# A change to a kernel

A Trainium2 kernel in raw Bass. Each change is traced through the code before it is run; then its result is given, and at the end why.

## The inputs

From the reference program:

~~~python
D_MODEL = 1024
BATCH = 1
SEQ = 1024
DEPTH = 1
MIX_WIDTH = D_MODEL
SB_HEADS = 8
SB_HEAD_DIM = 64
SB_WIDTH = SB_HEADS * SB_HEAD_DIM
SB_SCALE = SB_HEAD_DIM ** -0.5
MLA_HEADS = 4
QK_NOPE = 128
QK_ROPE = 64
V_DIM = 128
Q_LORA = 256
KV_LORA = 128
MLA_WIDTH = MLA_HEADS * V_DIM
MLA_SCALE = (QK_NOPE + QK_ROPE) ** -0.5
ROPE_BASE = 10000.0
IN_COLS = 3 * SB_WIDTH + Q_LORA + KV_LORA + QK_ROPE
D_FF = 4 * D_MODEL
BLOCK_Q = 128
NORM_EPS = 1e-6
_first_inputs = first_inputs
_narrow_inputs = first_inputs
MEM_LEN = 256
BRANCH_WIDTH = 512
N_BRANCHES = 5
GDN_HEADS = 4
GDN_HEAD_DIM = 128
GDN_CONV = 4
GDN_CHUNK = 64
CONF_WIDTH = 31
SWA_Q_HEADS = 8
SWA_KV_HEADS = 2
SWA_HEAD_DIM = 64
WINDOW = 128
REL_BUCKETS = 32
REL_MAX_DIST = 128
LRU_BLOCKS = 8
LRU_BLOCK_W = BRANCH_WIDTH // LRU_BLOCKS
LRU_CONV = 4
LRU_C = 8.0
XATTN_HEADS = 4
XATTN_HEAD_DIM = BRANCH_WIDTH // XATTN_HEADS
IN_COLS_2 = sum(SPLIT_SIZES)
_first_inputs_2 = second_inputs
def setup_inputs(seed=0):
    out = dict(first_inputs(seed))
    for name, value in second_inputs(seed + 1).items():
        if name != "x":
            out[name + "_2"] = value
    return out
def setup_inputs(seed=0):
    import zlib
    import numpy as np
    out = dict(_drawn_inputs(seed))
    spreads = {}
    factors = {'g_pre_2': 3.256,
     'g_post_2': 6.338,
     'b_in_2': 7.649,
     'a_log_2': 3.627,
     'a_dt_bias_2': 2.75,
     'a_norm_g_2': 26.596,
     'b_dw_b_2': 2.77,
     'b_ln_g_2': 29.917,
     'b_ln_b_2': 32.864,
     'c_sinks_2': 200.0,
     'rel_bias_2': 200.0,
     'd_conv_b_2': 62.376,
     'd_w_a_2': 64.0,
     'd_b_a_2': 64.0,
     'd_w_x_2': 64.0,
     'd_b_x_2': 42.896,
     'd_lambda_2': 56.408,
     'g_mem_2': 4.809,
     'd_conv_w_2': 8.0}
    for name, (base, spread) in spreads.items():
        noise = np.random.default_rng([zlib.crc32(name.encode()), seed]).standard_normal(out[name].shape)
        drawn = base * np.exp(spread * noise) if base else spread * noise
        out[name] = __import__('jax').numpy.asarray(drawn.astype(out[name].dtype))
    for name, factor in factors.items():
        out[name] = (out[name] * factor).astype(out[name].dtype)
    return out
~~~

## The kernel

This version passes the check below. Parts that the changes do not touch are left out, as marked.

~~~python
from collections import namedtuple
from contextlib import ExitStack, contextmanager
from math import pi
import numpy as np
import concourse.bass as bass
from concourse import mybir
F32 = mybir.dt.float32
I32 = mybir.dt.int32
F32R = mybir.dt.float32r
ALU = mybir.AluOpType
ACT = mybir.ActivationFunctionType
AX = mybir.AxisListType
P = 128
S = 1024
# ... lines 15 to 95 left out
class Mem:
# ... lines 97 to 111 left out
    def at(self, name, column, dtype, *shape):
        t = self.nc.alloc_sbuf_tensor_at(f"{name}_{self.nc.next_id()}", [P] + list(shape), dtype,
                                         offset=self.base + 4 * column)
        return t[(slice(None),) * (len(shape) + 1)]
    def c(self, at, w=P):
        return self.const[:, at:at + w]
    def p(self, name, k=0, w=1):
        at = PAR[name][0] + k
# ... lines 120 to 128 left out
    def take_split(self, name, *shape):
        n = int(np.prod(shape))
        self.top += -self.top % 8
        parts = [self.at(f"{name}_{part}", self.top + j * n, F32R, *shape) for j, part in enumerate(("hi", "lo"))]
# ... lines 133 to 137 left out
def phase(nc, *names):
    at = nc.next_id()
    sems = [nc.alloc_semaphore(f"{n}_{at}") for n in names]
# ... lines 141 to 144 left out
def three_passes(pe, out, w, x, first, last):
    pe.matmul(out, w.hi, x.hi, start=first, stop=False)
# ... lines 147 to 163 left out
        at = next(turn[2], None)
# ... lines 165 to 168 left out
class Rounds:
    def __init__(self, start, pace):
# ... lines 171 to 174 left out
        self.at = [start]
        for _, _, _, c0 in self.rounds:
# ... lines 177 to 188 left out
    def steps(self, u):
        _, g, kb, c0 = self.rounds[u]
# ... lines 191 to 199 left out
HALF_TILES = tuple(range(T_AZ, T_AZ + 5))
FeedUnit = namedtuple("FeedUnit", "kind tile half slot")
class Feed:
    def __init__(self):
# ... lines 204 to 207 left out
        for first in range(4, DC, 2):
            self.slots += [("o", first), ("o", first + 1)]
            at = len(self.slots) - 2
            self.units += [FeedUnit("o", first + t, h, at + t) for h in range(2) for t in range(2)]
# ... lines 212 to 240 left out
    def index(self, kind, tile, half):
        return next(n for n, u in enumerate(self.units) if (u.kind, u.tile, u.half) == (kind, tile, half))
# ... lines 243 to 246 left out
def first_block(nc, m, d):
# ... lines 248 to 253 left out
    first = [(0, 0), (1, 0), (0, 1), (1, 1)]
    units = first + [(j, h) for j in range(2, N_IN1) for h in range(2)]
# ... lines 256 to 355 left out
    first_o = [next(j for _, j, half, _ in ff.units if half == h) for h in range(2)]
    last_o = [[j for kind, j, half, _ in ff.units if (kind, half) == ("o", h)][-1] for h in range(2)]
# ... lines 358 to 363 left out
    def squares_added(n):
        seen = [h for _, _, h, _ in ff.units[:n]]
        return n - len(set(seen))
    def square_used(n):
        _, j, h, _ = ff.units[n]
# ... lines 369 to 372 left out
    with phase(nc, "params_in", "consts_in", "levels_in", "x_a", "x_b", "x_c", "x_d", "x_e", "x_f", "pos_in", "reduced", "sines", "signed", "tables_out",
# ... lines 374 to 410 left out
        held = [j for j, (kind, _) in enumerate(FRONT) if kind != "low" or j == FRONT.index(("low", 3))]
# ... lines 412 to 416 left out
        def _(sp):
# ... lines 418 to 491 left out
            def residual():
                for n, (_, j, h, _) in enumerate(ff.units[:2 * DC]):
# ... lines 494 to 521 left out
        def _(pe):
# ... lines 523 to 779 left out
        def _(act):
# ... lines 781 to 955 left out
            def hidden_units():
                for n, (kind, j, h, _) in enumerate(ff.units):
# ... lines 958 to 969 left out
            def mlp_sums():
                for n, (_, j, h, _) in enumerate(ff.units[:2 * DC]):
# ... lines 972 to 983 left out
            def mlp_highs():
                for n, (_, j, h, _) in enumerate(ff.units[:2 * DC]):
# ... lines 986 to 1025 left out
        def _(pool):
# ... lines 1027 to 1073 left out
        def _(dve):
# ... lines 1075 to 1262 left out
            def adds():
                yield stream(0)
                dve.tensor_tensor(gains, m.p("final_g", 0, 8), m.p("pre_g", 0, 8), ALU.mult).then_inc(gains_ready, 1)
                for n, (kind, j, h, _) in enumerate(ff.units):
# ... lines 1267 to 1274 left out
            def hidden_units():
                for n, (kind, j, h, _) in enumerate(ff.units):
# ... lines 1277 to 1293 left out
            def mlp_sums():
                for n, (_, j, h, _) in enumerate(ff.units[:2 * DC]):
# ... lines 1296 to 1302 left out
            def mlp_lows():
                for n, (_, j, h, _) in enumerate(ff.units[:2 * DC]):
# ... lines 1305 to 1375 left out
class Stream:
    def __init__(self, order):
        self.slots, self.units = [], []
        for j in order:
# ... lines 1380 to 1382 left out
            else:
                self.slots.append(("in2", j) if j < N_IN2 else ("gate", EARLY_GATES[j - N_IN2]))
                first = 1 if j in HALF_TILES else 0
                for h in range(first, 2):
                    self.units.append(Unit("in2", j, h, len(self.slots) - 1, h == first))
        self.done_at = {u.slot: n + 1 for n, u in enumerate(self.units)}
        self.slots += [("gate", BRANCHES[0] * DC), ("gate", BRANCHES[0] * DC + 1)]
    def index(self, kind, tile, half=1):
        return next(n for n, u in enumerate(self.units) if (u.kind, u.tile, u.half) == (kind, tile, half))
# ... lines 1392 to 1411 left out
def mixer_phase(nc, m, d):
    st = Stream(IN2_ORDER)
# ... lines 1414 to 1419 left out
    def place(j):
# ... lines 1421 to 1428 left out
    sx, se, sw, sw2, sacc, sea = (m.take(NB * 4 + 4) for _ in range(6))
# ... lines 1430 to 1440 left out
    gw, bw, gd, lt, ltb, eg = (m.take(BW) for _ in range(6))
    rows = m.take(2, 3, BW)
    at, attn, qd, inv_t = m.take(2, BW), m.take(2, BW), m.take(2, BW), m.take(2, BW)
# ... lines 1444 to 1450 left out
    mx, nm, rs, ri, dk, es = (m.take(2, 4) for _ in range(6))
# ... lines 1452 to 1472 left out
    with phase(nc, "weights_a", "weights_b", "w_hi", "w_lo", "unit_done", "kept_act", "zeroed", "short_chain",
# ... lines 1474 to 1514 left out
        def tile_stored(j):
            return stores(place(j))
        @block.sync
        def _(sp):
# ... lines 1519 to 1655 left out
        def _(pe):
# ... lines 1657 to 1762 left out
            def inverse():
                for c in range(NB):
# ... lines 1765 to 1774 left out
                    for lvl in range(1, 7):
                        first, second = ib[lvl % 2], ib[1 - lvl % 2]
# ... lines 1777 to 1781 left out
                        by_halves(first, masked, inv, lvl == 6 or 7 * c + lvl == 1).then_inc(mid_done, 1)
# ... lines 1783 to 1785 left out
                        if lvl < 6:
                            by_halves(second, turned, mid, lvl == 6 or 7 * c + lvl == 1).then_inc(low_done, 1)
                        yield at_i[c] + LEVEL * (lvl - 1) + 4.1
                        by_halves(first, mid, turned, lvl == 6 or 7 * c + lvl == 1).then_inc(up_done, 1)
            def by_halves(to, left, right, whole):
                for h in range(4):
                    if whole:
                        mm = pe.matmul(to[:, h * P:(h + 1) * P], hd(left)[:, h], hd(right)[:, h], start=True, stop=True)
                        continue
                    for part in range(2):
                        rows = slice(64 * part, 64 * part + 64)
                        mm = pe.matmul(to[rows, h * P + 64 * part:h * P + 64 * part + 64], hd(left)[:, h, rows],
# ... lines 1798 to 1929 left out
        def _(act):
            run = Tables(act)
            def gemm():
# ... lines 1933 to 1939 left out
                for n, unit in enumerate(st.units):
# ... lines 1941 to 1946 left out
                    else:
                        j = unit.tile
                        shift = shift_of(j)
                        if j < N_CONV:
                            q = place(j)
# ... lines 1952 to 1962 left out
                        else:
                            q = place(j)
# ... lines 1965 to 2155 left out
        def _(pool):
# ... lines 2157 to 2161 left out
        def _(dve):
# ... lines 2163 to 2419 left out
                            dve.wait_ge(t_turned, w - 1)
                        scores = pb_flat.rearrange("p (i f) -> p i f", i=4)[:, :, 0:width]
                        if g is None:
                            dve.tensor_scalar(sc[:, s], scores, float(P) ** -0.5, None, ALU.mult).then_inc(s_kept, 1)
                        else:
                            dve.wait_ge(band_in, 128)
                            dve.scalar_tensor_tensor(sc[:, s, :, 0:width], scores, 64.0 ** -0.5, bias[:, 4 * g:4 * g + 4, 2 * P - width:2 * P],
                                                     ALU.mult, ALU.add).then_inc(s_kept, 1)
                        dve.wait_ge(s_kept, w + 1)
                        if w >= 2:
                            dve.wait_ge(p_ready, 4 * (w - 1))
                        dve.tensor_reduce(mx[:, s], sc[:, s, :, 0:width], AX.X, ALU.max).then_inc(max_done, 1)
                        dve.wait_ge(max_done, w + 1)
                        if g is not None:
                            dve.tensor_tensor(mx[:, s], mx[:, s], m.p("sinks", 4 * g, 4), ALU.max).then_inc(max_sink, 1)
                            dve.wait_ge(max_sink, 2 * n + g + 1)
                            dve.tensor_tensor(dk[:, s], m.p("sinks", 4 * g, 4), mx[:, s], ALU.subtract).then_inc(sink_diff, 1)
                        dve.tensor_scalar(nm[:, s], mx[:, s], -1.0, None, ALU.mult).then_inc(negated, 1)
            def conformer():
                for j in range(BT):
                    yield T_CONFORM + 14.0 + 2.5 * j
                    if j == 0:
                        dve.wait_ge(mean_done, 1)
                    dve.scalar_tensor_tensor(cy[:, j], pb_flat, -1.0 / BW, cy[:, j], ALU.mult, ALU.add).then_inc(centred, 1)
                for j in range(BT):
                    yield T_CONFORM + 33.0 + 1.3 * j
                    dve.wait_ge(conf_root, 1)
                    dve.scalar_tensor_tensor(cy[:, j], cy[:, j], m.p("b_ln_g", j), croot, ALU.mult, ALU.mult).then_inc(conf_scaled, 1)
            woven(prepare(), inverse(), scan(), windows(), band(), lru(), memory(), decay_rates(), conformer(), short_convs(),
                  long_convs())
GATE_PAIRS = [b * DC + t for b in BRANCHES for t in (0, 2, 4) if (b, t) != (BRANCHES[0], 0)]
N_PAIRS = len(GATE_PAIRS)
PRODUCTS = (("a11", "b11", 0), ("s2", "t2", 1), ("s1", "t1", 2), ("s3", "t3", 1), ("a12", "b21", 0), ("s4", "b22", 2), ("a22", "t4", 1))
# ... lines 2453 to 2458 stand in the diff
        self.slots, self.units, self.starts, self.at, self.tick = [], [], [], begin, tick
        self.product_tick = product_tick
        self.pair_at = [begin + p * N_PROD * product_tick for p in range(N_PAIRS + 1)]
        self.at = self.pair_at[-1]
        for b in BRANCHES:
            self.starts.append(self.at)
            for pair in range(DC // 2):
                tiles = [b * DC + 2 * pair, b * DC + 2 * pair + 1]
                self.slots.append(("br", tiles[0]))
                last = b == BRANCHES[-1] and pair == DC // 2 - 1
                for n, (t, h) in enumerate([(0, 0), (1, 0), (0, 1), (1, 1)] if last else [(0, 0), (0, 1), (1, 0), (1, 1)]):
                    self.add("br", tiles[t], h, n == 0, BT, t * BT)
        self.starts.append(self.at)
        for h in range(2):
            for j in range(DC):
                self.slots.append(("out", j))
                self.add("out", j, h, True, DC, 0)
        self.done_at = {u.slot: n + 1 for n, u in enumerate(self.units)}
    def add(self, kind, tile, half, begins, kc, at):
        self.units.append(MergeUnit(kind, tile, half, len(self.slots) - 1, begins, kc, at, self.at))
        self.at += self.tick * kc / DC
    def count(self, kind, n):
        return sum(u.kind == kind for u in self.units[:n])
    def index(self, kind, tile, half):
        return next(n for n, u in enumerate(self.units) if (u.kind, u.tile, u.half) == (kind, tile, half))
# ... lines 2484 to 2490 stand in the diff
    gate_bias = m.p("b_gate", 0, 40)
    merged, res = m.res, m.res
    raw, ws = m.raw, m.weights
    plain_tiles = (BRANCHES[0] * DC, BRANCHES[0] * DC + 1)
    all_products = N_PROD * N_PAIRS
    split_f, split_r = m.at("split_plain", A_SPLIT, F32, 2, DC, S), m.at("split_parts", A_SPLIT, F32R, 2, DC, S)
    t_f, t_r = m.at("t_plain", A_Y, F32, 4, 2, BT, HALF), m.at("t_parts", A_Y, F32R, 4, 2, BT, HALF)
    left_f = [m.at("left_even", A_RES + 7 * HALF, F32, 7, HALF), m.at("left_odd", A_RES, F32, 7, HALF)]
    left_r = [m.at("left_even_lo", A_RES + 7 * HALF, F32R, 7, HALF), m.at("left_odd_lo", A_RES, F32R, 7, HALF)]
    high_at = [A_WORK + HALF * n for n in (0, 1, 2, 3, 4, 5, 8, 9, 6, 7)]
    high = [m.at("left_high", at, F32R, HALF) for at in high_at]
    z_first = [m.at("z_even", A_RES + 14 * HALF, F32, S), m.at("z_odd", A_WORK + 10 * HALF, F32, S)]
    z_ring = m.at("z_later", A_Y, F32, 4, S)
    sums = m.at("partial_sums", A_T, F32, 3, HALF)
    gate_out = m.at("gate_out", A_T + 3 * HALF, F32, 3, HALF)
    sg_first, sg_ring = m.at("gate_first", A_Y + 4 * S, F32, 3, S), m.at("gate_in", A_T, F32, 3, S)
    slot_raw = [m.at("first_raw", A_RES + 8 * HALF, F32, S), m.at("second_raw", A_RES + 12 * HALF, F32, S)]
    slot_lo = [m.at("first_lo", A_RES + 8 * HALF, F32R, S), m.at("second_lo", A_RES + 12 * HALF, F32R, S)]
    slot_hi = [m.at("first_hi", A_RES + 10 * HALF, F32R, S), m.at("second_hi", A_RES + 14 * HALF, F32R, S)]
    turned = Split(m.at("merged_hi", A_Y, F32R, DC, S), m.at("merged_lo", A_Y + DC * S, F32R, DC, S))
    out = m.at("out", A_SPLIT, F32, DC, S)
    sq, total = m.at("squares", A_SPLIT + DC * S, F32, 2, HALF), m.at("total", A_SPLIT + DC * S + S, F32, 2, HALF)
    tiles_in = [b * DC + t for b in BRANCHES for t in range(DC)]
    last = BRANCHES[-1] * DC
    out_end = [st.end(st.index("out", DC - 1, h)) for h in range(2)]
    n_sum = m.ps[:, 6]
    branch_units = 2 * DC
    def right(name):
        if name[0] == "b":
            r, c = int(name[1]) - 1, int(name[2]) - 1
            rows, cut = slice(BT * r, BT * r + BT), slice(c * HALF, (c + 1) * HALF)
            return m.split.hi[:, rows, cut], m.split.lo[:, rows, cut]
        part = t_r[:, int(name[1]) - 1]
# ... lines 2524 to 2539 left out
    def bank_of(p, place):
        return m.ps[:, 3 * (p % 2) + place]
# ... lines 2542 to 2549 left out
    def store_of(tile, half):
        if tile in plain_tiles:
            return 2 * plain_tiles.index(tile) + half
        p = next(n for n, first in enumerate(GATE_PAIRS) if tile in (first, first + 1))
        return 4 + 4 * p + {(1, 1): 0, (0, 0): 1, (0, 1): 2, (1, 0): 3}[tile - GATE_PAIRS[p], half]
    def used(tile, half):
        p = st.count("br", st.index("br", tile, half) + 1)
        return ("product", p) if p <= branch_units else ("added", p - branch_units)
    def start(n):
        return st.starts[n]
    with phase(nc, "weights_a", "weights_b", "w_hi", "w_lo", "unit_done", "plain_done", "gates_kept", "t_made", "t_hi", "t_lo_a", "t_lo_b",
               "pair_a", "pair_b", "s_made", "left_hi", "left_lo", "product_out", "first_kept", "sum_made", "corner_made", "gate_done",
# ... lines 2562 to 2565 left out
            block, weights_a, weights_b, w_hi, w_lo, unit_done, plain_done, gates_kept, t_made, t_hi, t_lo_a, t_lo_b,
            pair_a, pair_b, s_made, left_hi, left_lo, product_out, first_kept, sum_made, corner_made, gate_done,
            gate_a, gate_b, gate_c, sg_a, sg_b, sg_c, sg_d, sg_e, sg_f, product_done, added,
            y_a, y_b, y_c, y_d, z_silu, y_gated, y_hi_done, y_lo_done, merged_hi, merged_lo, half_hi, half_lo,
            res_a, res_b, res_c, res_d, out_kept, squared, gathered, summed, logged, rooted, scaled,
            done_dve, done_pool, all_out):
        landed, y_in, res_in = (weights_a, weights_b), (y_a, y_b, y_c, y_d), (res_a, res_b, res_c, res_d)
        pair_in, stored, sg_in = (pair_a, pair_b), (gate_a, gate_b, gate_c), ((sg_a, sg_b, sg_c), (sg_d, sg_e, sg_f))
        def slot_due(n):
            if n < 4:
                return st.pair_at[N_PAIRS] + (-18.0, -13.0, 1.0, 2.0)[n]
            return st.end(st.done_at[n - 2] - 1)
        def slot_free(n):
            if n == 0:
                return product_out, N_PROD * (N_PAIRS - 1)
            if n == 1:
                return y_gated, 3
            if n < 4:
                return product_out, all_products
            return unit_done, st.done_at[n - 2]
        def released(tile, half):
            what, p = used(tile, half)
            return (product_done if what == "product" else added), p
        def by_pool(j):
            return j % 2 == 1 and j < DC - 1
        def y_place_free(n):
            if n == 0:
                return plain_done, 4
            if n == 1:
                return product_out, N_PROD * (N_PAIRS - 1) + 6
            return unit_done, branch_units * (n - 1)
        @block.sync
        def _(sp):
            def pairs():
# ... lines 2600 to 2606 stand in the diff
                for n, (kind, j) in enumerate(st.slots):
                    yield slot_due(n) - (6.0 if n >= 4 else 0.0)
                    if n == 1:
                        sp.wait_ge(product_out, N_PROD * (N_PAIRS - 1))
                    elif n >= 4:
                        sp.wait_ge(w_lo, n - 1)
                    else:
                        sp.wait_ge(*slot_free(n))
                        if n >= 2:
                            sp.wait_ge(w_lo, n - 1)
                    to = weights_of(n)[0]
                    if kind == "br":
                        sp.dma_start(to, d["w_br"][j // DC, j % DC // 2]).then_inc(landed[n % 2], 16)
                    else:
                        sp.dma_start(to, d["w_out"][j]).then_inc(landed[n % 2], 16)
            def branches():
                for n, b in enumerate(BRANCHES):
                    for k in range(BT):
                        q = n * BT + k
                        yield st.pair_at[N_PAIRS - 5] + 16.0 * k if n == 0 else start(n - 1) + 1.0 + 2.0 * k
                        if k == 0:
                            sp.wait_ge(*y_place_free(n))
                            if n == 0:
                                sp.wait_ge(t_made, 8)
                            elif n == 1:
                                sp.wait_ge(product_out, all_products)
                        if n == 0 and k >= 2:
                            sp.wait_ge(y_gated, k - 1)
                        elif n >= 1:
                            sp.wait_ge(y_gated, q - 3)
                        sp.dma_start(y_plain(n, k), two(d["y"][b * BT + k])).then_inc(y_in[q % 4], 16)
                        sp.dma_start(z_in(n, k), d["in2"][Z_TILE[b] + k]).then_inc(y_in[q % 4], 16)
            def gates_in():
                for g, tile in enumerate(tiles_in):
                    yield st.pair_at[N_PAIRS] - 10.0 + 0.1 * g if g < 3 else st.units[st.index("br", tiles_in[g - 3], 1)].due + 4.0
                    if g == 0:
                        sp.wait_ge(product_out, N_PROD * (N_PAIRS - 1) + 2)
                    if 3 <= g < 6:
                        sp.wait_ge(corner_made, 3 * N_PAIRS)
                        for r in range(3):
                            sp.wait_ge(stored[r], 16 * ((4 + 4 * N_PAIRS + 2 - r) // 3))
# ... lines 2648 to 2662 left out
                        n = h * DC + j
                        yield st.units[st.index("out", j, h)].due + 6.0
                        if n == 0:
                            sp.wait_ge(merged_lo, DC - 2)
                            sp.wait_ge(half_lo, 4)
                        if n >= 4:
                            sp.wait_ge(res_in[n % 4], 16 * (n // 4))
                        sp.dma_start(res[:, j, cut], d["res"][j, :, cut]).then_inc(res_in[n % 4], 16)
            def outputs():
                for h in range(2):
                    for j in range(DC):
                        yield out_end[h] + 7.0 + (2.0 if h == 0 else 1.0) * j
                        dve_count = h * sum(not by_pool(i) for i in range(DC)) + sum(not by_pool(i) for i in range(j + 1))
                        pool_count = h * sum(by_pool(i) for i in range(DC)) + sum(by_pool(i) for i in range(j + 1))
                        if by_pool(j):
                            sp.wait_ge(done_pool, pool_count)
                        else:
                            sp.wait_ge(done_dve, dve_count)
                        sp.dma_start(d["out"][j * P:(j + 1) * P, h * HALF:(h + 1) * HALF], halves(out[:, j])[h]).then_inc(all_out, 16)
                sp.wait_ge(all_out, 16 * 2 * DC)
            woven(pairs(), weights(), branches(), gates_in(), residual(), outputs())
        @block.tensor
        def _(pe):
            def plain():
                for n in range(4):
                    t, h = n // 2, n % 2
                    for k in range(DC):
                        yield 5.45 * (n + k / DC)
                        cut = slice(k * P, (k + 1) * P)
                        hi, lo = ws.hi[:, t, cut], ws.lo[:, t, cut]
                        xh, xl = halves(m.split.hi[:, k])[h], halves(m.split.lo[:, k])[h]
                        pe.matmul(plain_bank(n), hi, xh, start=k == 0, stop=False)
                        pe.matmul(plain_bank(n), hi, xl, start=False, stop=False)
# ... lines 2696 to 2705 stand in the diff
                                pe.wait_ge(t_lo_a, {"t2": 1, "t3": 2}[name])
                            else:
                                pe.wait_ge(t_lo_b, {"t1": 1, "t4": 2}[name])
                        if i == 0 and p == 1:
                            pe.wait_ge(gates_kept, 4)
                        if i == 0 and p >= 2:
                            pe.wait_ge(gate_done, 4 * (p - 2) + 2)
                        elif i == 1 and p >= 2:
                            pe.wait_ge(corner_made, 3 * (p - 1))
                        elif i == 2 and p >= 2:
                            pe.wait_ge(corner_made, 3 * (p - 2) + 2)
                        elif i == 3:
                            pe.wait_ge(sum_made, 2 * p + 1)
                        elif i == 4:
                            pe.wait_ge(first_kept, p + 1)
                        elif i == 5:
                            pe.wait_ge(corner_made, 3 * p + 1)
                        elif i == 6:
                            pe.wait_ge(sum_made, 2 * p + 2)
                        lo, hi = left_r[p % 2][:, BLOCK[left]], high[q % N_HIGH]
                        xh, xl = right(name)
                        bank = bank_of(p, place)
                        for k in range(BT):
                            cut = slice(k * P, (k + 1) * P)
                            pe.matmul(bank, hi[:, cut], xh[:, k], start=k == 0 and i < 3, stop=False, skip_group_check=True)
                            pe.matmul(bank, hi[:, cut], xl[:, k], start=False, stop=False, skip_group_check=True)
                            mm = pe.matmul(bank, lo[:, cut], xh[:, k], start=False, stop=k == BT - 1, skip_group_check=True)
                        mm.then_inc(product_out, 1)
            def units():
                for n, unit in enumerate(st.units):
                    bank = m.ps[:, n % RING]
                    for k in range(unit.kc):
                        yield unit.due + st.tick * k / DC
                        if k == 0:
                            if unit.begins:
                                pe.wait_ge(w_lo, unit.slot + 1)
                            if n < RING:
                                p, place = N_PAIRS - 2 + n // 3, n % 3
                                if place == 0:
                                    pe.wait_ge(gate_done, 4 * p + 2)
                                else:
                                    pe.wait_ge(corner_made, 3 * p + (3 if place == 1 else 2))
# ... lines 2748 to 2759 left out
                        w = weights_of(unit.slot)[1]
                        hi, lo = w.hi[:, cut], w.lo[:, cut]
                        if unit.kind == "br":
                            turn = BRANCHES.index(unit.tile // DC)
                            xh, xl = y_hi(turn, k)[:, unit.half], y_lo(turn, k)[:, unit.half]
                        else:
                            xh, xl = halves(turned.hi[:, k])[unit.half], halves(turned.lo[:, k])[unit.half]
                        pe.matmul(bank, hi, xh, start=k == 0, stop=False)
                        pe.matmul(bank, hi, xl, start=False, stop=False)
                        mm = pe.matmul(bank, lo, xh, start=False, stop=k == unit.kc - 1)
                    mm.then_inc(unit_done, 1)
            def norm():
                for h in range(2):
                    yield out_end[h] + 3.0
                    pe.wait_ge(gathered, (DC - 1) * (h + 1))
                    if h:
                        pe.wait_ge(logged, 1)
                    pe.matmul(n_sum, m.c(C_ONE), total[:, h], start=True, stop=True).then_inc(summed, 1)
            woven(plain(), pairs(), units(), norm())
        @block.scalar
        def _(act):
            run = Tables(act)
            def weights():
                for n in range(len(st.slots)):
                    yield slot_due(n) + (0.1 if n >= 4 else 5.0)
                    act.wait_ge(landed[n % 2], 16 * (n // 2 + 1))
                    act.wait_ge(*slot_free(n))
                    to = weights_of(n)
                    run(to[1].hi, to[0], ACT.Copy).then_inc(w_hi, 1)
            def t_highs():
                for j, made, at in ((1, 3, 8.0), (2, 6, 14.0), (3, 6, 16.0), (4, 8, 19.0)):
                    yield at
                    act.wait_ge(t_made, made)
# ... lines 2793 to 2802 stand in the diff
                            act.wait_ge(s_made, 4 * p + {"s1": 1, "s2": 2, "s3": 3, "s4": 4}[left])
                        if q >= N_HIGH:
                            act.wait_ge(product_out, q - N_HIGH + 1)
                        elif q >= 4:
                            act.wait_ge(plain_done, 2 if q < 8 else 4)
                        run(high[q % N_HIGH], left_f[p % 2][:, BLOCK[left]], ACT.Copy).then_inc(left_hi, 1)
            def plain_gates():
                for n in range(4):
                    yield 5.45 * (n + 1) + 0.2
                    act.wait_ge(plain_done, n + 1)
                    if n == 3:
                        act.wait_ge(stored[0], 16)
                    run(gate_out[:, n % 3], plain_bank(n), ACT.Sigmoid, bias=gate_bias[:, plain_tiles[n // 2]:plain_tiles[n // 2] + 1]).then_inc(gates_kept, 1)
                    act.wait_ge(gates_kept, n + 1)
# ... lines 2817 to 2833 stand in the diff
                            act.wait_ge(corner_made, 3 * p + {0: 1, 2: 2, 3: 3}[i])
                            source = to
                        run(to, source, ACT.Sigmoid, bias=gate_bias[:, tile + r:tile + r + 1]).then_inc(gate_done, 1)
                        act.wait_ge(gate_done, 4 * p + i + 1)
                        act.dma_start(halves(d["gate"][tile + r])[c], to).then_inc(stored[e % 3], 16)
            def branches():
                for n in range(NBR):
                    for k in range(BT):
                        q = n * BT + k
                        yield st.pair_at[N_PAIRS - 5] + 16.0 * k + 8.0 if n == 0 else start(n - 1) + 9.0 + 4.0 * k
                        act.wait_ge(y_in[q % 4], 32 * (q // 4 + 1))
                        run(z_in(n, k), z_in(n, k), ACT.Silu).then_inc(z_silu, 1)
                    for k in range(BT):
                        q = n * BT + k
                        yield st.product(N_PAIRS - 1, 1) + 1.0 + 2.0 * k if n == 0 else start(n - 1) + 13.0 + 4.0 * k
                        act.wait_ge(y_gated, q + 1)
                        if k == 0 and n == 0:
                            act.wait_ge(product_out, N_PROD * (N_PAIRS - 1) + 1)
                        run(y_hi(n, k), y_plain(n, k), ACT.Copy).then_inc(y_hi_done, 1)
            def merged_split():
                for k in range(DC - 2):
                    yield st.end(st.index("br", last + k, 1)) + 1.8
                    act.wait_ge(*released(last + k, 1))
                    run(turned.hi[:, k], merged[:, k], ACT.Copy).then_inc(merged_hi, 1)
                for h in range(2):
                    for k in range(DC - 2, DC):
                        yield st.end(st.index("br", last + k, h)) + 1.9
                        act.wait_ge(*released(last + k, h))
                        run(halves(turned.hi[:, k])[h], halves(merged[:, k])[h], ACT.Copy).then_inc(half_hi, 1)
            def outputs():
                for h in range(2):
                    for j in range(DC):
                        n = st.index("out", j, h)
                        yield st.end(n) + 0.2
                        act.wait_ge(unit_done, n + 1)
                        run(halves(out[:, j])[h], m.ps[:, n % RING], ACT.Copy).then_inc(out_kept, 1)
                        q = h * DC + j
                        if q >= 2:
                            act.wait_ge(gathered, (q - 2) // DC * (DC - 1) + max((q - 2) % DC, 1))
                        act.wait_ge(out_kept, q + 1)
                        run(sq[:, j % 2], halves(out[:, j])[h], ACT.Square).then_inc(squared, 1)
            def roots():
                for h in range(2):
                    yield out_end[h] + 3.6
                    act.wait_ge(summed, h + 1)
                    run(total[:, h], n_sum, ACT.Ln, bias=m.c(C_EPS, 1), scale=1.0 / D).then_inc(logged, 1)
                    act.wait_ge(logged, h + 1)
                    run(total[:, h], total[:, h], ACT.Exp, scale=-0.5).then_inc(rooted, 1)
            woven(plain_gates(), gates(), t_highs(), outputs(), roots(), merged_split(), branches(), left_highs(), weights())
# ... lines 2883 to 2892 stand in the diff
                                           ALU.subtract).then_inc(left_lo, 1)
            def t_lows():
                for j, order, at in ((1, 1, 17.5), (4, 4, 23.5)):
                    yield at
                    pool.wait_ge(t_hi, order)
                    pool.wait_ge(t_made, 8)
                    pool.tensor_tensor(t_r[:, j - 1, 1], t_of(j), t_r[:, j - 1, 0].bitcast(F32), ALU.subtract).then_inc(t_lo_b, 1)
            def weights():
                for n in range(len(st.slots)):
                    yield slot_due(n) + (1.3 if n >= 4 else 6.2)
                    pool.wait_ge(w_hi, n + 1)
                    if n == 3:
                        pool.wait_ge(y_gated, BT)
                    to = weights_of(n)
                    pool.tensor_tensor(to[1].lo, to[0], to[1].hi.bitcast(F32), ALU.subtract).then_inc(w_lo, 1)
            def outputs():
                for h in range(2):
                    for j in range(DC):
                        if not by_pool(j):
                            continue
                        yield out_end[h] + 6.0 + (2.0 if h == 0 else 0.7) * (j + 1)
                        q = h * DC + j
                        part = halves(out[:, j])[h]
                        pool.wait_ge(scaled, q + 1)
                        pool.wait_ge(res_in[q % 4], 16 * (q // 4 + 1))
                        pool.tensor_tensor(part, part, halves(res[:, j])[h], ALU.add).then_inc(done_pool, 1)
            woven(left_lows(), t_lows(), weights(), outputs())
        @block.vector
        def _(dve):
            def turned_sums():
                yield 1.0
                b12, b11, b22, b21 = (plain_right(n) for n in ("b12", "b11", "b22", "b21"))
                dve.tensor_tensor(t_of(3), b12[0], b12[1], ALU.add).then_inc(t_made, 1)
                dve.tensor_tensor(t_of(1), b11[0], b11[1], ALU.add).then_inc(t_made, 1)
                dve.wait_ge(t_made, 2)
                dve.tensor_tensor(t_of(1), t_of(3), t_of(1), ALU.subtract).then_inc(t_made, 1)
                dve.tensor_tensor(t_of(2), b22[0], b22[1], ALU.add).then_inc(t_made, 1)
                dve.wait_ge(t_made, 4)
                yield 8.0
                dve.tensor_tensor(t_f[:, 1, 0], t_of(2), t_of(1), ALU.subtract).then_inc(t_made, 1)
                dve.tensor_tensor(t_of(3), t_of(2), t_of(3), ALU.subtract).then_inc(t_made, 1)
                yield 12.0
                dve.tensor_tensor(t_of(4), b21[0], b21[1], ALU.add).then_inc(t_made, 1)
                dve.wait_ge(t_made, 7)
                dve.tensor_tensor(t_of(4), t_of(4), t_f[:, 1, 0], ALU.subtract).then_inc(t_made, 1)
                for n, j in enumerate((2, 3)):
                    yield 17.0 + 3.0 * n
                    dve.wait_ge(t_hi, j)
                    dve.wait_ge(t_made, 8)
                    lo, hi = (0, 1) if j == 2 else (1, 0)
                    dve.tensor_tensor(t_r[:, j - 1, lo], t_f[:, j - 1, lo], t_r[:, j - 1, hi].bitcast(F32), ALU.subtract).then_inc(t_lo_a, 1)
# ... lines 2944 to 2953 stand in the diff
                    dve.tensor_tensor(w[:, 2], w[:, 0], w[:, 2], ALU.subtract).then_inc(s_made, 1)
                    dve.wait_ge(s_made, 4 * p + 2)
                    dve.tensor_tensor(w[:, 6], w[:, 1], w[:, 5], ALU.subtract).then_inc(s_made, 1)
# ... lines 2957 to 2975 stand in the diff
                        dve.tensor_tensor(gate_out[:, e % 3], start_of, bank_of(p, place), ALU.add).then_inc(corner_made, 1)
            def branches():
                for n in range(NBR):
                    for k in range(BT):
                        q = n * BT + k
                        yield st.pair_at[N_PAIRS - 5] + 16.0 * k + 10.0 if n == 0 else start(n - 1) + 11.0 + 4.0 * k
                        dve.wait_ge(z_silu, q + 1)
                        dve.tensor_tensor(y_plain(n, k), y_plain(n, k), two(z_in(n, k)), ALU.mult).then_inc(y_gated, 1)
                    for k in range(BT):
                        q = n * BT + k
                        yield st.product(N_PAIRS - 1, 1) + 3.0 + 2.0 * k if n == 0 else start(n - 1) + 15.0 + 4.0 * k
                        dve.wait_ge(y_hi_done, q + 1)
                        dve.tensor_tensor(y_lo(n, k), y_plain(n, k), y_hi(n, k).bitcast(F32), ALU.subtract).then_inc(y_lo_done, 1)
            def products():
                for n, unit in enumerate(st.units):
                    if unit.kind != "br":
                        continue
                    yield st.end(n) + 0.2
                    t, h = unit.tile % DC, unit.half
                    turn, p = BRANCHES.index(unit.tile // DC), st.count("br", n)
                    g = tiles_in.index(unit.tile)
                    gate, to = halves(gate_tile(g))[h], halves(merged[:, t])[h]
                    dve.wait_ge(sg_in[g >= 3][g % 3], 16 * max(g // 3, 1))
                    dve.wait_ge(unit_done, n + 1)
                    if turn == 0:
                        dve.tensor_tensor(to, gate, m.ps[:, n % RING], ALU.mult).then_inc(product_done, 1)
                    else:
                        dve.tensor_tensor(gate, gate, m.ps[:, n % RING], ALU.mult).then_inc(product_done, 1)
                        dve.wait_ge(product_done, p + 1)
                        dve.tensor_tensor(to, to, gate, ALU.add).then_inc(added, 1)
            def merged_split():
                for k in range(DC - 2):
                    yield st.end(st.index("br", last + k, 1)) + 3.0
# ... lines 3009 to 3052 left out
def layout(inp):
# ... lines 3054 to 3134 left out
    out["params"] = np.ascontiguousarray(np.concatenate([vec[n] for n, _ in _PAR], 1))
# ... lines 3136 to 3148 left out
~~~

## The check

Each version is built for the chip and then run in the instruction-level simulator with its race detector on. The run must end, and the outputs must be finite and agree with the reference within bounds. A version can fail by a data race, a semaphore race, a deadlock, NaN or inf, wrong values, a read of memory that it has not written, or a refusal by the build. The simulator fills memory that was never written with NaN and refuses most reads of bytes that still belong to an earlier tile. The race detector takes semaphore waits and drains, with what follows from them, as order. Queue order serves between TensorE's matmuls and transposes, except in the row-tile case below; on another engine it does not order a compute instruction's write after an earlier compute instruction's read, whatever the distance. It also counts as data races, when nothing orders them, two engines on one PSUM bank and 32-partition quadrant, reads included; two matmuls from different row tiles of one tiling mode into one bank and quadrant; and two Pool instructions in which different Q7 cores both read or both write the same 16 partitions, the cores being counted from each operand's start partition. A wait on an engine's compute instruction covers its earlier compute instructions. Most reads of SBUF or PSUM bytes last written under another tensor's name are refused, padding included.

## Change 1, to the kernel above

~~~diff
--- before.py
+++ after.py
@@ -2453,6 +2453,10 @@
 N_PROD = len(PRODUCTS)
 BLOCK = {"a11": 0, "a12": 1, "s3": 2, "a22": 3, "s1": 4, "s2": 5, "s4": 6}
 N_HIGH = 10
+PRODUCT_ORDER = ([(0, 0), (1, 0), (0, 4), (0, 1), (0, 2), (0, 3), (0, 5), (0, 6)] + [(1, i) for i in range(1, N_PROD)]
+                 + [(p, i) for p in range(2, N_PAIRS) for i in range(N_PROD)])
+def products_to(p, i):
+    return PRODUCT_ORDER.index((p, i)) + 1
 MergeUnit = namedtuple("MergeUnit", "kind tile half slot begins kc at due")
 class Merge:
     def __init__(self, tick, product_tick, begin):
@@ -2484,7 +2488,8 @@
     def end(self, n):
         return self.units[n].due + self.tick * self.units[n].kc / DC
     def product(self, p, i):
-        return self.pair_at[p] + i * self.product_tick
+        whole = min(int(i), N_PROD - 1)
+        return self.pair_at[0] + (products_to(p, whole) - 1 + i - whole) * self.product_tick
 def merge_phase(nc, m, d):
     st = Merge(5.45, 2.73, 21.8)
     N, RING = len(st.units), 6
@@ -2600,7 +2605,7 @@
                 for p, tile in enumerate(GATE_PAIRS):
                     yield st.pair_at[p - 1] + 0.1 if p >= 2 else -5.0 + p
                     if p >= 2:
-                        sp.wait_ge(product_out, N_PROD * (p - 1))
+                        sp.wait_ge(product_out, products_to(p - 2, N_PROD - 1))
                     for r in range(2):
                         sp.dma_start(left_f[p % 2][:, 2 * r:2 * r + 2].rearrange("p a f -> p (a f)"), d["w_gate"][tile + r]).then_inc(pair_in[p % 2], 16)
             def weights():
@@ -2696,10 +2701,9 @@
                         mm = pe.matmul(plain_bank(n), lo, xh, start=False, stop=k == DC - 1)
                     mm.then_inc(plain_done, 1)
             def pairs():
-                for p in range(N_PAIRS):
-                    for i, (left, name, place) in enumerate(PRODUCTS):
+                for q, (p, i) in enumerate(PRODUCT_ORDER):
+                        left, name, place = PRODUCTS[i]
                         yield st.product(p, i)
-                        q = N_PROD * p + i
                         pe.wait_ge(left_lo, q + 1)
                         if p == 0 and name[0] == "t":
                             if name in ("t2", "t3"):
@@ -2793,10 +2797,9 @@
                     to, source = (1, 0) if j == 2 else (0, 1)
                     run(t_r[:, j - 1, to], t_f[:, j - 1, source], ACT.Copy).then_inc(t_hi, 1)
             def left_highs():
-                for p in range(N_PAIRS):
-                    for i, (left, _, _) in enumerate(PRODUCTS):
-                        q = N_PROD * p + i
-                        yield st.pair_at[p] - 14.0 + 1.9 * i
+                for q, (p, i) in enumerate(PRODUCT_ORDER):
+                        left = PRODUCTS[i][0]
+                        yield st.pair_at[p] - (13.0 if i in (0, 4, 6) else 10.5) + 1.5 * i if p >= 2 else 6.0 + 1.6 * q
                         if i == 0:
                             act.wait_ge(pair_in[p % 2], 32 * (p // 2 + 1))
                         if left[0] == "s":
@@ -2817,17 +2820,17 @@
                     act.dma_start(halves(d["gate"][plain_tiles[n // 2]])[n % 2], gate_out[:, n % 3]).then_inc(stored[n % 3], 16)
             def gates():
                 for p, tile in enumerate(GATE_PAIRS):
-                    yield st.product(p, 1) + 0.1
-                    act.wait_ge(product_out, N_PROD * p + 1)
+                    yield max(st.product(p, 0) + st.product_tick, st.product(p, 1) if p == 1 else 0.0) + 0.1
+                    act.wait_ge(product_out, products_to(p, 0))
                     if p >= 1:
                         act.wait_ge(corner_made, 3 * p)
                     run(sums[:, 0], bank_of(p, 0), ACT.Copy).then_inc(first_kept, 1)
                     for i, (r, c, at) in enumerate(((1, 1, 4.65), (0, 0, 5.3), (0, 1, 6.5), (1, 0, 7.5))):
-                        yield st.product(p, at)
+                        yield st.product(p, {0: 3, 1: 4, 2: 5, 3: 6}[i]) + (1.65, 1.3, 1.5, 1.5)[i] * st.product_tick
                         e = 4 + 4 * p + i
                         to = gate_out[:, e % 3]
                         if (r, c) == (0, 0):
-                            act.wait_ge(product_out, N_PROD * p + 5)
+                            act.wait_ge(product_out, products_to(p, 4))
                             act.wait_ge(stored[e % 3], 16 * (e // 3))
                             source = bank_of(p, 0)
                         else:
@@ -2883,10 +2886,9 @@
         @block.gpsimd
         def _(pool):
             def left_lows():
-                for p in range(N_PAIRS):
-                    for i, (left, _, _) in enumerate(PRODUCTS):
-                        q = N_PROD * p + i
-                        yield st.pair_at[p] - 13.5 + 1.9 * i
+                for q, (p, i) in enumerate(PRODUCT_ORDER):
+                        left = PRODUCTS[i][0]
+                        yield st.pair_at[p] - 9.5 + 1.4 * i if p >= 2 else 7.0 + 1.6 * q
                         pool.wait_ge(s_made, 4 * p + 4)
                         pool.wait_ge(left_hi, q + 1)
                         pool.tensor_tensor(left_r[p % 2][:, BLOCK[left]], left_f[p % 2][:, BLOCK[left]], high[q % N_HIGH].bitcast(F32),
@@ -2944,10 +2946,10 @@
             def left_sums():
                 for p in range(N_PAIRS):
                     w = left_f[p % 2]
-                    yield st.pair_at[p] - 14.5 if p else 6.0
+                    yield st.pair_at[p] - 12.8 if p else 6.0
                     dve.wait_ge(pair_in[p % 2], 32 * (p // 2 + 1))
                     if p >= 2:
-                        dve.wait_ge(product_out, N_PROD * (p - 1))
+                        dve.wait_ge(product_out, products_to(p - 2, N_PROD - 1))
                     dve.tensor_tensor(w[:, 4], w[:, 2], w[:, 3], ALU.add).then_inc(s_made, 1)
                     dve.wait_ge(s_made, 4 * p + 1)
                     dve.tensor_tensor(w[:, 5], w[:, 4], w[:, 0], ALU.subtract).then_inc(s_made, 1)
@@ -2957,19 +2959,19 @@
             def corners():
                 for p in range(N_PAIRS):
                     first, second, third = (sums[:, j] for j in range(3))
-                    yield st.product(p, 2) + 0.2
-                    dve.wait_ge(product_out, N_PROD * p + 2)
+                    yield st.product(p, 1) + st.product_tick + 0.2
+                    dve.wait_ge(product_out, products_to(p, 1))
                     dve.wait_ge(first_kept, p + 1)
                     if p >= 1:
                         dve.wait_ge(corner_made, 3 * p)
                     dve.tensor_tensor(second, first, bank_of(p, 1), ALU.add).then_inc(sum_made, 1)
-                    yield st.product(p, 4) + 0.2
-                    dve.wait_ge(product_out, N_PROD * p + 4)
+                    yield st.product(p, 3) + st.product_tick + 0.2
+                    dve.wait_ge(product_out, products_to(p, 3))
                     dve.tensor_tensor(third, first, bank_of(p, 1), ALU.add).then_inc(sum_made, 1)
-                    for i, (start_of, place, at) in enumerate(((third, 2, 4.3), (second, 2, 6.1), (first, 1, 7.1))):
-                        yield st.product(p, at)
+                    for i, (start_of, place, at) in enumerate(((third, 2, 3 + 1.3), (second, 2, 5 + 1.1), (first, 1, 7.1))):
+                        yield st.product(p, int(at) - 1) + (at - int(at) + 1) * st.product_tick
                         e = 4 + 4 * p + (0, 2, 3)[i]
-                        dve.wait_ge(product_out, N_PROD * p + (4, 6, 7)[i])
+                        dve.wait_ge(product_out, products_to(p, (3, 5, 6)[i]))
                         if i == 0:
                             dve.wait_ge(sum_made, 2 * p + 2)
                         dve.wait_ge(stored[e % 3], 16 * (e // 3))
~~~

### Trace

1. Hunks, in order.
 - `PRODUCT_ORDER` and `products_to` are new: a global product sequence and its `product_out` counts.
 - `Merge.product` takes its time from that sequence.
 - `pairs` (sync): the reload of `left_f[p % 2]` waits on `products_to(p - 2, 6)`.
 - `pairs` (tensor) walks `PRODUCT_ORDER`; `q` indexes `left_lo` and `high[q % N_HIGH]`.
 - `left_highs` (scalar) takes the same order and new times.
 - `gates`: new times and new `product_out` counts.
 - `left_lows` (gpsimd): same order, new times.
 - `left_sums` and `corners` (vector): new times and counts.
 - No shape, tile or semaphore is added.

2. The order by q: 0 (0,0), 1 (1,0), 2 (0,4), 3 (0,1), 4 (0,2), 5 (0,3), 6 (0,5), 7 (0,6), 8..13 (1,1)..(1,6), 14 (2,0), and so on. Each (p,i) occurs once. From p=2 on, the index is 7p+i, so the unedited counts such as `N_PROD * (N_PAIRS - 1)` and `all_products` keep their meaning. `product(p, i)` for p >= 2 equals the old value. For `at` = 4.3, 6.1 and 7.1, `int(at) - 1` is 3, 5 and 6, matching `(3, 5, 6)[i]`.

3. Do the shared indices agree? `left_hi`, `left_lo` and `product_out` each count in one order on one engine, and all three loops enumerate the same list. `high[q % 10]` is rewritten after `product_out >= q - 9`, which is the completion of product q-10, its last user; that product itself waited for `left_lo`, so the Pool read is covered. q=4..9 keep the `plain_done` waits by slot. All counts match.

4. Is the left data ready and not overwritten early? In `left_highs`, `pair_in` is awaited only at i == 0. (0,0) comes before every other pair-0 entry and (1,0) before the other pair-1 entries, so (0,4) at q=2 is covered. Pool overwrites blocks with low parts only after `s_made >= 4 * p + 4`, so the lows of a11 (pair 1) at q=1 cannot destroy `w[:, 0]` before the sums read it. The reload for p=2 waits for `products_to(0, 6)` = 8, which includes all seven pair-0 products; p=3 waits for 14, which includes (1,0) at 2 and (1,6) at 14. No early overwrite results.

5. PSUM. (0,0) starts bank 0, (1,0) starts bank 3, then (0,4) adds to bank 0 with `start=k == 0 and i < 3` false. The Trainium skill's PSUM page confines a first matmul's clearing to its own bank and the quadrants it writes, so the start in bank 3 does not disturb bank 0. (0,4) keeps `pe.wait_ge(first_kept, p + 1)`, so the scalar copy of the a11·b11 partial is over. (1,0) keeps `gates_kept >= 4`, and all later pair-1 products follow it on the queue, so its move ahead still protects banks 3 to 5 from plain-gate readers. `plain_bank` itself is left out. Banks 1 and 2: (0,3) waits for `sum_made` 1, (0,5) for `corner_made` 1, (0,6) for `sum_made` 2; the two sums read bank 1 after counts 4 and 6, which are (0,1) and (0,3).

6. Operands: (0,4) takes b21 and needs no t part. t2 at q=3 still has `t_lo_a` 1, t1 at q=4 `t_lo_b` 1, t3 `t_lo_a` 2, t4 `t_lo_b` 2. Pair 1 uses t parts only from q=8 on, after all of these.

7. Can the early (1,0) deadlock? It needs `left_lo` 2; Pool q=1 (due 8.6) waits `s_made >= 8`. Vector issues `left_sums` p=1 at 40.91 - 12.8 = 28.11. Ahead of it on that queue are `turned_sums` (last due 20.0, `t_hi` 3), while the first corner is due 29.99 + 2.93 = 32.92. `t_hi` 3 is issued on scalar at 16.0, before scalar q=8 at 18.8, which itself waits for `s_made` 6. So vector reaches the pair-1 sums, needing only `pair_in[1]` 32, loaded without a wait. Pool is released.

8. Scalar queue after that: q=10 (22.0) waits product 1. `plain_gates` n=3 is also 22.0; either order works, because (0,0) does not need `gates_kept`. q=11 (23.6) waits product 2, (1,0), whose `gates_kept` 4 is issued before. `gates` p=0 (21.8 + 2.73 + 0.1 = 24.63) gives `first_kept` 1. q=12 (25.2) waits product 3, (0,4), which needs exactly that. q=13 (26.8) waits product 4, (0,1), which needs vector's `t_lo_a` from 17.0. Every producer precedes its consumer.

9. Pool: `t_lows` j=1 at 17.5 follows q=6 (16.6); j=4 at 23.5 follows q=10 (23.0), which needs `left_hi` 11 and hence product 1 only. t4's high is scalar work at 19.0, behind q=8. No circle forms.

10. Pair 0's tail: sum at 32.92 (product 4), sum at 38.38 (product 6), corners at 39.00, 41.18 and 43.91 (6, 7, 8). Corner 3 has e=7 and needs `stored[1] >= 32`: n=1 and e=4; e=4 is stored by scalar at 39.95, needing corner 1 only. In `gates` the (0,0) output is due 30.81 but comes after i=0 in its generator, and product count 3 is long met. `gates` p=1 then waits `corner_made` 3 before rewriting `sums[:, 0]`, and supplies `first_kept` 2 before scalar q=14 at 47.02. Vector's first corner for p=1 (46.57) precedes `left_sums` p=2 (47.22), whose reload needs product 8.

11. A middle pair, times relative to pair_at[p]: scalar (p,0) at -13.0 needs the reload, gated by (p-2,6), and product (p-2,4). `first_kept` for p-1 is at -16.3, before it; corner 3 of p-2 is at -18.9, earlier still. (p,6), due -4.0 but issued after (p,5) at -3.0, needs (p-1,3), whose `sum_made` comes from vector at -13.45, ahead of `left_sums` at -12.8. Pool (p,0) at -9.5 needs those sums. The last pair's highs end near N-21 and lows at N-20.2, ahead of the weight work at N-13 and N-11.8. The chain moves forward.

12. Correction to a looser point in step 8: `woven` is mostly left out, so issue by due time is the reading used. Generators whose due time steps back merely issue next; none of the waits above breaks from that.

13. Weighing: no fault is found. The riskiest new access is (0,4) accumulating into bank 0 so soon after (0,0), closed by `pe.wait_ge(first_kept, p + 1)`; the riskiest wait is Pool q=1 on pair 1's sums, closed by 28.11 preceding 32.92 on vector. The forecast is that the version passes.

Verdict before the run: it passes the check (chance of passing: 87 in 100).

### Result

The version passed the check. It also gave the right result on a Trainium2 chip.

## Why change 1 passed

A near version failed with a data race:

~~~text
RaceCondition: Single-core race (core 0)
WRITE(left_even_21007_21008) without proper synchronization with prior op READ(left_even_lo_21011_21012) which is PE instruction #10633, but this WRITE is only synchronized with PE instructions through #10630. The current op is SDMA packets on HWDGE queue of SP (qSPDynamicHW) engines 0,1,2,3,4,5,6,7,8,9,10,11,12,13,14,15 (#367 on engine 0).
[cut]
~~~

From that version to this one:

~~~diff
--- before.py
+++ after.py
@@ -2606,5 +2606,5 @@
                     yield st.pair_at[p - 1] + 0.1 if p >= 2 else -5.0 + p
                     if p >= 2:
-                        sp.wait_ge(product_out, N_PROD * (p - 1))
+                        sp.wait_ge(product_out, products_to(p - 2, N_PROD - 1))
                     for r in range(2):
                         sp.dma_start(left_f[p % 2][:, 2 * r:2 * r + 2].rearrange("p a f -> p (a f)"), d["w_gate"][tile + r]).then_inc(pair_in[p % 2], 16)
@@ -2950,5 +2950,5 @@
                     dve.wait_ge(pair_in[p % 2], 32 * (p // 2 + 1))
                     if p >= 2:
-                        dve.wait_ge(product_out, N_PROD * (p - 1))
+                        dve.wait_ge(product_out, products_to(p - 2, N_PROD - 1))
                     dve.tensor_tensor(w[:, 4], w[:, 2], w[:, 3], ALU.add).then_inc(s_made, 1)
                     dve.wait_ge(s_made, 4 * p + 1)
~~~

The place most easily broken is the reload of `left_f[0]` for pair 2. Moving (1,0) to q=1 pushes (0,6) to q=7, so pair 0 is finished only at `product_out` 8. The sync queue waits for `products_to(p - 2, N_PROD - 1)`, which is 8 at p=2.

The near version kept `N_PROD * (p - 1)`, which is 7 there. Count 7 covers products up to (0,5) and leaves (0,6) open. That product multiplies `a22`, block 3 of `left_r[0]`, and the reload with r=1 writes blocks 2 and 3. The message names this shape: a DMA write to `left_even` against a TensorE read of `left_even_lo`, instruction #10633, with order only through #10630. That #10633 is the first `lo` matmul of (0,6) is likely, as the message does not name the product.

At p=3 both forms give 14, and later pairs agree too, so only p=2 was at fault. In the passing kernel the old order put (0,6) at count 7, so the same expression was right there.

The rule comes from the code's counts and the message: a wait covers only the products counted up to it.

The trace in hindsight. The forecast was right. Step 4 decided it: the reload for p=2 waits for 8 and so includes (0,6), where the near version's 7 did not. Step 13 ranked other risks higher, but the reload had been closed by its own line.

Step 11 has two wrong values, neither affecting the verdict. "corner 3 of p-2 is at -18.9" should be -18.8 (-38.22 + 19.38). "highs end near N-21" should be about N-22.1 (-19.11 - 3.0).

Steps 5, 8 and 12 leaned on left-out lines, `plain_bank` and `woven`; the pass settles, for this version, the doubts over deadlock and PSUM sharing left there.

To carry over. When a change reorders products that share one completion counter, recompute each buffer-reuse wait as the position of the last reader in the new order; check the first reuse, where interleaved pairs make an old multiple one short.
